# A change to a kernel

A Trainium2 kernel in Tile. Each change is traced through the code before it is run; then its result is given, and at the end why.

## The inputs

From the reference program:

~~~python
D_MODEL = 1024
BATCH = 1
SEQ = 512
DEPTH = 1
NORM_EPS = 1e-6
CHUNK = 128
N_BRANCHES = 2
GMLP_WIDTH = D_MODEL
GMLP_GROUPS = 8
GMLP_GROUP_DIM = GMLP_WIDTH // GMLP_GROUPS
SSM_EXPAND = 2
D_INNER = SSM_EXPAND * D_MODEL
HEAD_DIM = 64
N_SSM_HEADS = D_INNER // HEAD_DIM
N_SSM_GROUPS = 8
HEADS_PER_GROUP = N_SSM_HEADS // N_SSM_GROUPS
D_STATE = 128
CONV_WIDTH = 4
CONV_DIM = D_INNER + 2 * N_SSM_GROUPS * D_STATE
SSM_NORM_GROUP = D_INNER // N_SSM_GROUPS
D_FF = 4 * D_MODEL
IN_PROJ_DIM = 2 * GMLP_WIDTH + D_INNER + CONV_DIM + N_SSM_HEADS + N_BRANCHES * D_MODEL
_SPLITS = tuple(np.cumsum([2 * GMLP_WIDTH, D_INNER, CONV_DIM, N_SSM_HEADS]).tolist())
kernel_name = "hybrid_gmlp_ssd_gated_block"
_first_inputs = setup_inputs
_narrow_inputs = setup_inputs
~~~

The reference program's inputs, by name, type and shape:

~~~text
x: float32 [1, 512, 1024]
norm_mix_g: float32 [1, 1024]
w_in: float32 [1, 1024, 10272]
conv_w: float32 [1, 4, 1, 4096]
conv_b: float32 [1, 4096]
dt_bias: float32 [1, 32]
a_log: float32 [1, 32]
d_skip: float32 [1, 32]
ssm_norm_g: float32 [1, 2048]
v_norm_g: float32 [1, 1024]
v_norm_b: float32 [1, 1024]
w_spatial: float32 [1, 8, 128, 128]
b_spatial: float32 [1, 8, 128]
b_gates: float32 [1, 2048]
w_proj_a: float32 [1, 1024, 1024]
w_proj_b: float32 [1, 2048, 1024]
w_out: float32 [1, 1024, 1024]
norm_mlp_g: float32 [1, 1024]
w_mlp_up: float32 [1, 1024, 4096]
w_mlp_down: float32 [1, 4096, 1024]
norm_final_g: float32 [1024]
~~~

## The kernel

This version passes the check below.

~~~python
import heapq
from contextlib import ExitStack
import numpy as np
import concourse.bass as bass
import concourse.tile as tile
from concourse import mybir
from concourse._compat import with_exitstack
F32 = mybir.dt.float32
F32R = mybir.dt.float32r
AF = mybir.ActivationFunctionType
ALU = mybir.AluOpType
PSUM = bass.MemoryType.PSUM
DRAM = bass.MemoryType.DRAM
P = 128
T = 512
NT = T // P
DM = 1024
KD = DM // P
NH = 32
NG = 8
R = NH // NG
HD = 64
DFF = 4096
EPS = 1e-6
SA, SI, SB, SC = 8, 7, 8, 8
N2D = 10
WARM = 2, 0
PV_CONVW, PV_CONVB, PV_BG, PV_SSMG = 0, 128, 160, 176
PV_N = 192
SL = 1024
@with_exitstack
def block_kernel(ctx: ExitStack, tc: tile.TileContext, x, w_all, wspt, pvec, hvec, g_mix, g_mlp, g_fin, v_g, v_b,
                 b_sp, out):
    nc = tc.nc
    def pool(name, bufs=1, **kw):
        return tc.tile_pool(name=name, bufs=bufs, reuse_waits="tile", **kw)
    const = ctx.enter_context(pool("const"))
    wpool = ctx.enter_context(pool("wpool"))
    ps = ctx.enter_context(pool("ps", space=PSUM))
    dram = ctx.enter_context(pool("dram", space=DRAM))
    small = ctx.enter_context(pool("small"))
    dtp = ctx.enter_context(pool("dtp"))
    big = ctx.enter_context(pool("big"))
    ctx.enter_context(tc.manual_schedule(engines={mybir.EngineType.PE}))
    def acc_tile():
        return ps.tile([P, T], F32, tag="acc", name="acc", bufs=4)
    def sm_tile():
        return ps.tile([P, T], F32, tag="sm", name="sm", bufs=4)
    class Slabs:
        def __init__(self):
            self.ready, self.raws, self.loaded, self.made = [], [], 0, 0
            self.n = w_all.shape[0]
        def load(self):
            if self.loaded < self.n:
                raw = wpool.tile([P, SL], F32, tag="wraw", name="wraw", bufs=2)
                nc.sync.dma_start(raw, w_all[self.loaded])
                self.raws.append(raw)
                self.loaded += 1
        def make(self, lo_eng=None):
            if self.made == self.n:
                return
            if not self.raws:
                self.load()
            raw = self.raws.pop(0)
            hi = wpool.tile([P, SL], F32R, tag="whi", name="whi", bufs=4)
            lo = wpool.tile([P, SL], F32R, tag="wlo", name="wlo", bufs=4)
            nc.scalar.copy(hi, raw)
            (lo_eng or nc.vector).tensor_sub(lo, raw, hi.bitcast(F32))
            self.ready.append((hi, lo))
            self.made += 1
        def ahead(self, n):
            while len(self.ready) < n and self.made < self.n:
                self.make()
        def take(self, ahead=2):
            if not self.ready:
                self.make()
            s = self.ready.pop(0)
            self.ahead(ahead)
            return s
    slabs = Slabs()
    class Weave:
        def __init__(self):
            self.now, self.due, self.seq = 0.0, [], 0
        def at(self, delay, fn):
            heapq.heappush(self.due, (self.now + delay, self.seq, fn))
            self.seq += 1
        def step(self, d=1.0):
            self.now += d
            while self.due and self.due[0][0] <= self.now:
                heapq.heappop(self.due)[2]()
        def flush(self):
            while self.due:
                heapq.heappop(self.due)[2]()
    wv = Weave()
    def mm3(o, st, mv, first, last, d=1.0):
        nc.tensor.matmul(o, st[0], mv[1], start=first, stop=False)
        nc.tensor.matmul(o, st[1], mv[0], start=False, stop=False)
        nc.tensor.matmul(o, st[0], mv[0], start=False, stop=last)
        wv.step(d)
    def cut(pair, *idx):
        return tuple(a[(slice(None),) + idx] for a in pair)
    def wk(w, k, n=P):
        return cut(w, slice(k * n, (k + 1) * n))
    def tsl(t):
        return slice(t * P, (t + 1) * P)
    def tok_major(actT, evac, order="slabs"):
        accs = [acc_tile() for _ in range(NT)]
        def unit(t, kk, w):
            for j in range(2):
                k = 2 * kk + j
                mm3(accs[t], cut(actT, k, tsl(t)), wk(w, j, T), k == 0, k == KD - 1)
        if order == "slabs":
            for kk in range(4):
                w = slabs.take()
                for t in range(NT):
                    unit(t, kk, w)
                    if kk == 3:
                        evac(t, accs[t])
        else:
            w = slabs.take()
            for t in range(NT):
                unit(t, 0, w)
            ws = [slabs.take(0) for _ in range(3)]
            slabs.ahead(1)
            for t in range(NT):
                for kk in (1, 2, 3):
                    unit(t, kk, ws[kk - 1])
                evac(t, accs[t])
    def chan_major(actT, evac, n=1, ahead=2):
        for i in range(n):
            w = slabs.take(ahead)
            acc = acc_tile()
            for k in range(KD):
                mm3(acc, wk(w, k), cut(actT, k), k == 0, k == KD - 1)
            evac(i, acc)
    pv = const.tile([P, PV_N], F32, name="pv")
    hv = const.tile([P, 96], F32, name="hv")
    def rms_scale(ss):
        ms = small.tile([P, 1], F32, tag="rms_ms", name="rms_ms", bufs=4)
        nc.vector.tensor_scalar(ms, ss, 1.0 / DM, EPS, ALU.mult, ALU.add)
        rs = small.tile([P, 1], F32, tag="rms_rs", name="rms_rs", bufs=4)
        nc.gpsimd.tensor_tensor(rs, ms, mhalf[:, :1], ALU.pow)
        return rs
    def rms_norm(xt, gs, work):
        sq = work.tile([P, DM], F32, tag="rms_sq", name="rms_sq", bufs=1)
        ss = small.tile([P, 1], F32, tag="rms_ss", name="rms_ss", bufs=4)
        nc.scalar.activation(sq, xt, AF.Square, accum_out=ss)
        rs = rms_scale(ss)
        h = work.tile([P, DM], F32, tag="rms_h", name="rms_h", bufs=2)
        for b in range(2):
            hb = slice(b * T, (b + 1) * T)
            nc.vector.scalar_tensor_tensor(h[:, hb], xt[:, hb], rs, gs[b], ALU.mult, ALU.mult)
        return h
    def half_T(h, t, b, actT):
        pt = sm_tile()
        for j in range(4):
            nc.tensor.transpose(pt[:, tsl(j)], h[:, tsl(4 * b + j)], ident)
        ptv = pt.rearrange("p (j q) -> p j q", j=4)
        hi, lo = cut(actT, slice(4 * b, 4 * b + 4), tsl(t))
        nc.scalar.copy(hi, ptv)
        nc.vector.tensor_sub(lo, ptv, hi.bitcast(F32))
    def to_T(h, t, actT):
        for b in range(2):
            half_T(h, t, b, actT)
    ht_cm = pool("htp")
    htp = ht_cm.__enter__()
    hT = tuple(htp.tile([P, KD, T], F32R, name=n) for n in ("hTh", "hTl"))
    mA = big.tile([P, KD, T], F32, tag="big", name="mA")
    NC = NT * NH
    dt, ddt, ecs, cdec, cs = (dtp.tile([P, NT, NH], F32, name=n) for n in ("dt", "ddt", "ecs", "cdec", "cs"))
    csd = dram.tile([NT, NH, P], F32, name="csd")
    def flat(a):
        return a.rearrange("p t h -> p (t h)")
    ya_cm = pool("ya")
    yap = ya_cm.__enter__()
    yA = tuple(yap.tile([P, KD, T], F32R, name=n) for n in ("yah", "yal"))
    gm_cm = pool("gm")
    gm = gm_cm.__enter__()
    v = gm.tile([P, NT, DM], F32, name="v")
    ph0_cm = pool("ph0")
    ph0 = ph0_cm.__enter__()
    grow = ph0.tile([1, DM], F32, name="grow")
    xts = [ph0.tile([P, DM], F32, tag="xt", name="xt", bufs=4) for _ in range(NT)]
    halves = [slice(0, T), slice(T, DM)]
    with tc.manual_schedule():
        nc.scalar.dma_start(grow, g_mix[None, :])
        def load_x(t, parts=1):
            for b in range(parts):
                hb = slice(b * DM // parts, (b + 1) * DM // parts)
                nc.sync.dma_start(xts[t][:, hb], x[t * P:(t + 1) * P, hb])
        raws = [wpool.tile([P, SL], F32, tag="wraw", name="wraw", bufs=2) for _ in range(2)]
        load_x(0, 2)
        load_x(1)
        for i in range(2):
            for b in range(2):
                nc.sync.dma_start(raws[i][:, halves[b]], w_all[i, :, halves[b]])
        load_x(2)
        load_x(3)
        nc.sync.dma_start(hv, hvec.partition_broadcast(P))
        slabs.loaded = slabs.made = 2
        ones = const.tile([P, P], F32, name="ones")
        nc.gpsimd.memset(ones, 1.0)
        ident = const.tile([P, P], F32, name="ident")
        nc.gpsimd.affine_select(ident, ones, pattern=[[-1, P]], base=0, channel_multiplier=1,
                                compare_op=ALU.is_equal, fill=0.0)
        mhalf = const.tile([P, 4], F32, name="mhalf")
        nc.gpsimd.memset(mhalf, -0.5)
        triu = const.tile([P, P], F32, name="triu")
        nc.gpsimd.affine_select(triu, ones, pattern=[[1, P]], base=0, channel_multiplier=-1,
                                compare_op=ALU.is_ge, fill=0.0)
        warm = acc_tile()
        def keep_warm(n):
            for _ in range(n):
                nc.tensor.matmul(warm[:, :P], ident, ident, start=True, stop=True)
        keep_warm(WARM[0])
        gps = []
        for b in range(2):
            gp = sm_tile()
            nc.tensor.matmul(gp, ones[0:1, :], grow[:, halves[b]], start=True, stop=True)
            gps.append(gp)
        keep_warm(WARM[1])
        hs, rs = [], []
        sq = ph0.tile([P, DM], F32, tag="rms_sq", name="rms_sq", bufs=1)
        parts = [tuple(wpool.tile([P, SL], F32R, tag=n, name=n, bufs=4) for n in ("whi", "wlo")) for _ in range(2)]
        def square(t, n=1):
            ss = [small.tile([P, 1], F32, tag="rms_ss", name="rms_ss", bufs=4) for _ in range(n)]
            for b in range(n):
                hb = slice(b * DM // n, (b + 1) * DM // n)
                nc.scalar.activation(sq[:, hb], xts[t][:, hb], AF.Square, accum_out=ss[b])
            if n == 2:
                nc.vector.tensor_add(ss[0], ss[0], ss[1])
            rs.append(rms_scale(ss[0]))
        def gain(t):
            h = ph0.tile([P, DM], F32, tag="rms_h", name="rms_h", bufs=2)
            for b in range(2):
                nc.vector.scalar_tensor_tensor(h[:, halves[b]], xts[t][:, halves[b]], rs[t], gps[b], ALU.mult, ALU.mult)
            hs.append(h)
        def part(i, b, eng):
            if eng is None:
                nc.scalar.copy(parts[i][0][:, b], raws[i][:, b])
            else:
                eng.tensor_sub(parts[i][1][:, b], raws[i][:, b], parts[i][0][:, b].bitcast(F32))
        accs = [acc_tile() for _ in range(NT)]
        def vstep(t, k):
            w = cut(parts[k // 2], halves[k % 2])
            st = cut(hT, k, tsl(t))
            for i, (a, b) in enumerate(((0, 0), (1, 0), (0, 1))):
                nc.tensor.matmul(accs[t], st[a], w[b], start=k == 0 and i == 0, stop=False)
            wv.step()
        def hi_part(i, b):
            part(i, halves[b], None)
        def lo_part(i, b, eng):
            part(i, halves[b], eng)
        square(0, 2)
        gain(0)
        square(1)
        hi_part(0, 0)
        half_T(hs[0], 0, 0, hT)
        lo_part(0, 0, nc.gpsimd)
        hi_part(0, 1)
        half_T(hs[0], 0, 1, hT)
        lo_part(0, 1, nc.gpsimd)
        vstep(0, 0)
        vstep(0, 1)
        gain(1)
        for b in range(2):
            hi_part(1, b)
        lo_part(1, 0, nc.vector)
        lo_part(1, 1, nc.gpsimd)
        square(2)
        to_T(hs[1], 1, hT)
        vstep(0, 2)
        vstep(0, 3)
        gain(2)
        square(3)
        for k in range(2):
            vstep(1, k)
        to_T(hs[2], 2, hT)
        for k in range(2, 4):
            vstep(1, k)
        gain(3)
        for k in range(2):
            vstep(2, k)
        to_T(hs[3], 3, hT)
        for k in range(2, 4):
            vstep(2, k)
        slabs.make()
        slabs.make()
        for k in range(4):
            vstep(3, k)
    def vunit(t, kk, w):
        for j in range(2):
            k = 2 * kk + j
            mm3(accs[t], cut(hT, k, tsl(t)), wk(w, j, T), k == 0, k == KD - 1)
    for kk in (2, 3):
        w = slabs.take()
        for t in range(NT):
            vunit(t, kk, w)
            if kk == 3:
                nc.scalar.activation(v[:, t, 0:T], accs[t], AF.Gelu)
    ph0_cm.__exit__(None, None, None)
    nc.sync.dma_start(pv, pvec)
    dtw_cm = pool("dtw")
    dtw = dtw_cm.__enter__()
    xr = dtw.tile([P, NT, NH], F32, name="dt_x")
    da = dtw.tile([P, NT, NH], F32, name="dt_da")
    def dt_evac(_, acc):
        dtT = dtw.tile([NH, T], F32, name="dtT")
        nc.scalar.copy(dtT, acc[0:NH, :])
        def token_major():
            tp = sm_tile()
            for t in range(NT):
                nc.tensor.transpose(tp[:, t * NH:(t + 1) * NH], dtT[:, tsl(t)], ident[0:NH, 0:NH])
            nc.vector.tensor_tensor(xr, tp[:, :NC].rearrange("p (t h) -> p t h", t=NT),
                                    hv[:, None, 0:32].broadcast_to([P, NT, NH]), ALU.add)
            xf = flat(xr)
            ax, e, d, u, u2, q = (dtw.tile([P, NC], F32, name=f"dt_{i}") for i in range(6))
            nc.vector.scalar_tensor_tensor(ax, xf, -1.0, xf, ALU.mult, ALU.max)
            nc.scalar.activation(e, ax, AF.Exp, scale=-1.0)
            aexp = dtw.tile([P, NH], F32, name="dt_a")
            nc.scalar.activation(aexp, hv[:, 32:64], AF.Exp)
            nc.vector.tensor_scalar_add(d, e, 2.0)
            nc.vector.reciprocal(d, d)
            nc.vector.tensor_mul(u, e, d)
            nc.vector.tensor_mul(u2, u, u)
            nc.vector.tensor_scalar_mul(q, u2, 1.0 / 15.0)
            for m in (13, 11, 9, 7, 5, 3):
                nc.vector.scalar_tensor_tensor(q, q, 1.0 / m, u2, ALU.add, ALU.mult)
            nc.vector.scalar_tensor_tensor(q, q, 1.0, u, ALU.add, ALU.mult)
            nc.vector.tensor_scalar_max(xf, xf, 0.0)
            nc.vector.scalar_tensor_tensor(flat(dt), q, 2.0, xf, ALU.mult, ALU.add)
            nc.vector.tensor_tensor(da, dt, aexp[:, None, :].broadcast_to([P, NT, NH]), ALU.mult)
            nc.vector.tensor_scalar_mul(flat(da), flat(da), -1.0)
        def cumulate():
            cps = sm_tile()
            nc.tensor.matmul(cps[:, 0:NC], triu, flat(da), start=True, stop=True)
            nc.tensor.matmul(cps[:, NC:2 * NC], ones, flat(da), start=True, stop=True)
            nc.vector.tensor_copy(flat(cs), cps[:, 0:NC])
            nc.scalar.activation(flat(ecs), cps[:, 0:NC], AF.Exp)
            nc.scalar.activation(flat(cdec), cps[:, NC:2 * NC], AF.Exp)
            nc.vector.tensor_sub(flat(ddt), cps[:, NC:2 * NC], flat(cs))
            nc.scalar.activation(flat(ddt), flat(ddt), AF.Exp)
            nc.vector.tensor_mul(flat(ddt), flat(ddt), flat(dt))
        def store():
            tps = sm_tile()
            nc.tensor.transpose(tps[:, 0:P], flat(cs), ident)
            csT = dtw.tile([P, P], F32, name="csT")
            nc.vector.tensor_copy(csT, tps[:, 0:P])
            nc.sync.dma_start(csd.rearrange("t h l -> (t h) l"), csT)
        wv.at(4, token_major)
        wv.at(26, cumulate)
        wv.at(34, store)
    chan_major(hT, dt_evac)
    gm2_cm = pool("gm2")
    gm2 = gm2_cm.__enter__()
    wsp = gm2.tile([P, NG, P], F32, name="wsp")
    nc.sync.dma_start(wsp, wspt)
    nc.gpsimd.tensor_tensor(wsp, wsp, triu[:, None, :].broadcast_to([P, NG, P]), ALU.mult)
    bsp = gm2.tile([P, NG, P], F32, name="bsp")
    nc.sync.dma_start(bsp, b_sp.partition_broadcast(P))
    vgb = gm2.tile([P, DM], F32, name="vgb")
    nc.sync.dma_start(vgb, v_g.partition_broadcast(P))
    vbb = gm2.tile([P, DM], F32, name="vbb")
    nc.sync.dma_start(vbb, v_b.partition_broadcast(P))
    def v_evac(t, acc):
        nc.scalar.activation(v[:, t, T:2 * T], acc, AF.Gelu)
        st = small.tile([P, 2, 6], F32, tag="bnst", name="bnst", bufs=2)
        for i in range(2):
            nc.vector.bn_stats(st[:, i, :], v[:, t, i * T:(i + 1) * T])
        mv = small.tile([P, 2], F32, tag="bnmv", name="bnmv", bufs=2)
        nc.vector.bn_aggr(mv, st.rearrange("p a b -> p (a b)"))
        rs = small.tile([P, 1], F32, tag="bnrs", name="bnrs", bufs=2)
        nc.vector.tensor_scalar_add(mv[:, 1:2], mv[:, 1:2], EPS)
        nc.gpsimd.tensor_tensor(rs, mv[:, 1:2], mhalf[:, :1], ALU.pow)
        nc.vector.scalar_tensor_tensor(v[:, t, :], v[:, t, :], mv[:, 0:1], vgb, ALU.subtract, ALU.mult)
        nc.vector.scalar_tensor_tensor(v[:, t, :], v[:, t, :], rs, vbb, ALU.mult, ALU.add)
    tok_major(hT, v_evac)
    def ga_evac(n, acc):
        nc.scalar.activation(mA[:, n, :], acc, AF.Sigmoid, bias=pv[:, PV_BG + n:PV_BG + n + 1])
    chan_major(hT, ga_evac, KD)
    wv.flush()
    for g in range(NG):
        s = gm.tile([P, NT, P], F32, tag="s", name="s", bufs=2)
        def mix(g=g, s=s):
            sp = sm_tile()
            for t in range(NT):
                nc.tensor.matmul(sp[:, tsl(t)], v[:, t, tsl(g)], wsp[:, g, :], start=True, stop=True)
            nc.vector.tensor_tensor(s, sp.rearrange("p (t q) -> p t q", t=NT),
                                    bsp[:, g:g + 1, :].broadcast_to([P, NT, P]), ALU.add)
        def u_evac(_, acc, g=g, s=s):
            u = gm.tile([P, T], F32, tag="u", name="u", bufs=2)
            nc.scalar.activation(u, acc, AF.Gelu)
            sf = s.rearrange("p t q -> p (t q)")
            nc.vector.tensor_mul(sf, sf, u)
            nc.scalar.copy(yA[0][:, g, :], sf)
            nc.vector.tensor_sub(yA[1][:, g, :], sf, yA[0][:, g, :].bitcast(F32))
        wv.at(2, mix)
        chan_major(hT, u_evac)
    gm2_cm.__exit__(None, None, None)
    dtw_cm.__exit__(None, None, None)
    gm_cm.__exit__(None, None, None)
    def pa_evac(n, acc):
        nc.vector.tensor_mul(mA[:, n, :], acc, mA[:, n, :])
    chan_major(yA, pa_evac, KD)
    ya_cm.__exit__(None, None, None)
    ybp_cm = pool("ybp")
    ybp = ybp_cm.__enter__()
    yB = tuple(ybp.tile([P, KD, T], F32R, name=n) for n in ("yBh", "yBl"))
    pB = ybp.tile([P, KD, T], F32, name="pB")
    sd_cm = pool("ssd")
    sd = sd_cm.__enter__()
    zcur = {}
    def z_pair(gp):
        zs = sd.tile([P, NT, T], F32, tag="zs", name="zs", bufs=1)
        zcur[gp] = zs
        def z_evac(t, acc):
            nc.scalar.activation(zs[:, t, :], acc, AF.Silu)
        tok_major(hT, z_evac)
    def xbc(g):
        xc = sd.tile([P, 4, T], F32, tag="xc", name="xc", bufs=2)
        def conv(i, acc):
            ct = (2 * g, 2 * g + 1, 16 + g, 24 + g)[i]
            cw = pv[:, PV_CONVW + 4 * ct:PV_CONVW + 4 * ct + 4]
            cv = sd.tile([P, T], F32, tag="cv", name="cv", bufs=2)
            nc.scalar.activation(cv, acc, AF.Identity, scale=cw[:, 3:4], bias=pv[:, PV_CONVB + ct:PV_CONVB + ct + 1])
            for s_ in (1, 2, 3):
                nc.vector.scalar_tensor_tensor(cv[:, s_:], acc[:, :T - s_], cw[:, 3 - s_:4 - s_], cv[:, s_:],
                                               ALU.mult, ALU.add)
            nc.scalar.activation(xc[:, i, :], cv, AF.Silu)
        chan_major(hT, conv, 4)
        return xc
    def ssd(g, xc, last_delay=None):
        h0, h1 = R * g, R * (g + 1)
        st = {}
        def bc(a, c):
            return a[:, c, h0:h1].unsqueeze(2).broadcast_to([P, R, HD])
        def r4(a):
            return a.rearrange("p (r d) -> p r d", r=R)
        def stage_a(c):
            if c == 0:
                st["yg"] = sd.tile([P, NT, 256], F32, tag="yg", name="yg", bufs=2)
                st["ss"] = small.tile([P, NT], F32, tag="yss", name="yss", bufs=2)
            cl = tsl(c)
            csb = sd.tile([P, R, P], F32, tag="csb", name="csb", bufs=2)
            nc.sync.dma_start(csb, csd[c, h0:h1, :].partition_broadcast(P))
            sx = sm_tile()
            nc.tensor.matmul(sx[:, 3 * P:4 * P], xc[:, 2, cl], xc[:, 3, cl], start=True, stop=True)
            for i in range(3):
                nc.tensor.transpose(sx[:, tsl(i)], xc[:, i, cl], ident)
            lm = sd.tile([P, R, P], F32, tag="lm", name="lm", bufs=2)
            for r in range(R):
                nc.vector.tensor_scalar(lm[:, r, :], csb[:, r, :], cs[:, c, h0 + r:h0 + r + 1], 0.0,
                                        ALU.subtract, ALU.min)
            lmf = lm.rearrange("p r q -> p (r q)")
            nc.scalar.activation(lmf, lmf, AF.Exp)
            xb = sd.tile([P, 3 * P], F32, tag="xb", name="xb", bufs=2)
            nc.scalar.copy(xb, sx[:, 0:3 * P])
            xb4 = r4(xb[:, 0:256])
            cbm = sd.tile([P, P], F32, tag="cbm", name="cbm", bufs=2)
            nc.vector.tensor_mul(cbm, sx[:, 3 * P:4 * P], triu)
            nc.vector.tensor_tensor(lm, lm, cbm[:, None, :].broadcast_to([P, R, P]), ALU.mult)
            xdt = sd.tile([P, R, HD], F32, tag="xdt", name="xdt", bufs=2)
            nc.gpsimd.tensor_tensor(xdt, xb4, bc(dt, c), ALU.mult)
            if c < NT - 1:
                xdd = sd.tile([P, R, HD], F32, tag="xdd", name="xdd", bufs=2)
                nc.gpsimd.tensor_tensor(xdd, xb4, bc(ddt, c), ALU.mult)
            else:
                xdd = None
            xD = sd.tile([P, 256], F32, tag="xD", name="xD", bufs=2)
            nc.gpsimd.tensor_tensor(r4(xD), xb4, hv[:, 64 + h0:64 + h1].unsqueeze(2).broadcast_to([P, R, HD]), ALU.mult)
            st[c] = lm, xb, xdt, xdd, xD
        def stage_b(c):
            lm, xb, xdt, xdd, xD = st.pop(c)
            yp = sm_tile()
            hs = st.get("hs")
            if c < NT - 1:
                stp = sm_tile()
                nc.tensor.matmul(stp[:, 0:256], xb[:, 256:384], xdd.rearrange("p r d -> p (r d)"), start=True, stop=True)
                hn = sd.tile([P, 256], F32, tag="hs", name="hs", bufs=2)
                if c == 0:
                    nc.vector.tensor_copy(hn, stp[:, 0:256])
                else:
                    nc.vector.tensor_tensor(r4(hn), r4(hs), bc(cdec, c), ALU.mult)
                    nc.vector.tensor_add(hn, hn, stp[:, 0:256])
                st["hs"] = hn
            if c > 0:
                nc.tensor.matmul(yp[:, 256:512], xc[:, 3, tsl(c)], hs, start=True, stop=True)
            for r in range(R):
                nc.tensor.matmul(yp[:, r * HD:(r + 1) * HD], lm[:, r, :], xdt[:, r, :], start=True, stop=True)
            yv = st["yg"][:, c, :]
            if c > 0:
                nc.vector.tensor_tensor(r4(yv), r4(yp[:, 256:512]), bc(ecs, c), ALU.mult)
                nc.gpsimd.tensor_tensor(xD, xD, yv, ALU.add)
            nc.vector.tensor_add(yv, yp[:, 0:256], xD)
            nc.vector.tensor_mul(yv, yv, zcur[g // 2][:, c, (g % 2) * 256:(g % 2) * 256 + 256])
            sq = sd.tile([P, 256], F32, tag="ysq", name="ysq", bufs=1)
            nc.scalar.activation(sq, yv, AF.Square, accum_out=st["ss"][:, c:c + 1])
            if c == NT - 1:
                ss = st["ss"]
                rs = small.tile([P, NT], F32, tag="yrs", name="yrs", bufs=2)
                nc.vector.tensor_scalar(ss, ss, 1.0 / 256, EPS, ALU.mult, ALU.add)
                nc.gpsimd.tensor_tensor(rs, ss, mhalf, ALU.pow)
                for c_ in range(NT):
                    nc.vector.tensor_scalar_mul(st["yg"][:, c_, :], st["yg"][:, c_, :], rs[:, c_:c_ + 1])
        def stage_c(j):
            tp = sm_tile()
            for c in range(NT):
                nc.tensor.transpose(tp[:, tsl(c)], st["yg"][:, c, tsl(j)], ident)
            i = 2 * g + j
            sg = pv[:, PV_SSMG + i:PV_SSMG + i + 1]
            hi, lo = cut(yB, i % KD)
            nc.scalar.activation(hi, tp, AF.Copy, scale=sg)
            nc.vector.scalar_tensor_tensor(lo, tp, sg, hi.bitcast(F32), ALU.mult, ALU.subtract)
        for c in range(NT):
            wv.at(SA + SI * c, lambda c=c: stage_a(c))
            wv.at(SA + SI * c + SB, lambda c=c: stage_b(c))
        for j in range(2):
            wv.at(last_delay or SA + SI * 3 + SB + SC + j, lambda j=j: stage_c(j))
    def pb1_evac(n, acc):
        nc.scalar.copy(pB[:, n, :], acc)
    for g in range(NG):
        xc = xbc(g)
        if g % 2 == 0:
            z_pair(g // 2)
        ssd(g, xc, last_delay=KD * KD + 2 if g == 4 else None)
        if g == 4:
            chan_major(yB, pb1_evac, KD)
    def gb_evac(n, acc):
        sg = sd.tile([P, T], F32, tag="cv", name="sgb", bufs=2)
        nc.scalar.activation(sg, acc, AF.Sigmoid, bias=pv[:, PV_BG + KD + n:PV_BG + KD + n + 1])
        nc.vector.tensor_mul(pB[:, n, :], pB[:, n, :], sg)
        nc.vector.tensor_add(mA[:, n, :], mA[:, n, :], pB[:, n, :])
        nc.vector.tensor_copy(pB[:, n, :], sg)
    chan_major(hT, gb_evac, KD)
    wv.flush()
    sd_cm.__exit__(None, None, None)
    mg_cm = pool("mg", side="right")
    mg = mg_cm.__enter__()
    mg_t = tuple(mg.tile([P, KD, T], F32R, name=n) for n in ("mh", "ml"))
    def pb2_evac(n, acc):
        m = mg.tile([P, T], F32, tag="m", name="m", bufs=2)
        nc.vector.tensor_mul(m, acc, pB[:, n, :])
        nc.vector.tensor_add(m, m, mA[:, n, :])
        hi, lo = cut(mg_t, n)
        nc.scalar.copy(hi, m)
        nc.vector.tensor_sub(lo, m, hi.bitcast(F32))
    chan_major(yB, pb2_evac, KD)
    x1 = big.tile([P, NT, DM], F32, tag="big", name="x1")
    for t in range(NT):
        nc.sync.dma_start(x1[:, t, :], x[t * P:(t + 1) * P, :])
    def res_evac(nh):
        def evac(t, acc):
            xs = x1[:, t, nh * T:(nh + 1) * T]
            nc.vector.tensor_add(xs, acc, xs)
        return evac
    ybp_cm.__exit__(None, None, None)
    ht_cm.__exit__(None, None, None)
    tok_major(mg_t, res_evac(0))
    n2 = ctx.enter_context(pool("n2"))
    gbc = n2.tile([P, DM], F32, name="gbc2")
    nc.sync.dma_start(gbc, g_mlp.partition_broadcast(P))
    gfb = n2.tile([P, DM], F32, name="gfb")
    nc.sync.dma_start(gfb, g_fin.partition_broadcast(P))
    h2T = tuple(n2.tile([P, KD, T], F32R, name=n) for n in ("h2h", "h2l"))
    def n2_evac(t, acc):
        res_evac(1)(t, acc)
        h = rms_norm(x1[:, t, :], (gbc[:, 0:T], gbc[:, T:DM]), n2)
        wv.at(N2D, lambda: to_T(h, t, h2T))
    tok_major(mg_t, n2_evac, order="tokens")
    mg_cm.__exit__(None, None, None)
    mp_cm = pool("mlp")
    mp = mp_cm.__enter__()
    for qd in range(4):
        aT = tuple(mp.tile([P, KD, T], F32R, tag=n, name=n, bufs=1) for n in ("ah", "al"))
        def up_evac(n, acc):
            r_ = mp.tile([P, T], F32, tag="relu", name="relu", bufs=2)
            nc.scalar.activation(r_, acc, AF.Relu)
            nc.vector.tensor_mul(r_, r_, r_)
            hi, lo = cut(aT, n)
            nc.scalar.copy(hi, r_)
            nc.vector.tensor_sub(lo, r_, hi.bitcast(F32))
        if qd == 0:
            ws = [slabs.take(0) for _ in range(4)]
            accs = [acc_tile() for _ in range(4)]
            for hf in range(2):
                hc = slice(hf * 256, (hf + 1) * 256)
                for n in range(4):
                    for k in range(KD):
                        mm3(accs[n][:, hc], wk(ws[n], k), cut(h2T, k, hc), k == 0, k == KD - 1, d=0.5)
                    if hf == 1:
                        up_evac(n, accs[n])
                        slabs.ahead(min(n + 1, 2))
            chan_major(h2T, lambda i, acc: up_evac(4 + i, acc), 4)
        else:
            chan_major(h2T, up_evac, KD)
        if qd < 3:
            for nh in range(2):
                tok_major(aT, res_evac(nh))
    ss = [small.tile([P, 1], F32, tag="fss", name="fss", bufs=8) for _ in range(2 * NT)]
    def fin(nh):
        def evac(t, acc):
            res_evac(nh)(t, acc)
            xs = x1[:, t, nh * T:(nh + 1) * T]
            sq = n2.tile([P, DM], F32, tag="rms_sq", name="rms_sq", bufs=1)
            nc.scalar.activation(sq[:, 0:T], xs, AF.Square, accum_out=ss[2 * t + nh])
            if nh == 0:
                nc.vector.tensor_mul(xs, xs, gfb[:, 0:T])
                return
            nc.vector.tensor_add(ss[2 * t], ss[2 * t], ss[2 * t + 1])
            rs = rms_scale(ss[2 * t])
            o = n2.tile([P, DM], F32, tag="rms_h", name="rms_h", bufs=2)
            nc.scalar.activation(o[:, 0:T], x1[:, t, 0:T], AF.Copy, scale=rs)
            nc.sync.dma_start(out[t * P:(t + 1) * P, 0:T], o[:, 0:T])
            nc.vector.scalar_tensor_tensor(o[:, T:DM], xs, rs, gfb[:, T:DM], ALU.mult, ALU.mult)
            nc.sync.dma_start(out[t * P:(t + 1) * P, T:DM], o[:, T:DM])
        return evac
    tok_major(aT, fin(0))
    tok_major(aT, fin(1), order="tokens")
    mp_cm.__exit__(None, None, None)
def _stationary(w):
    k, n = w.shape
    return w.reshape(k // P, P, n // P, P).transpose(2, 1, 0, 3).reshape(n // P, P, k)
def _moving(w):
    k, n = w.shape
    return w.reshape(k // 256, 2, P, n // T, T).transpose(3, 0, 2, 1, 4).reshape(n // T, k // 256, P, SL)
def _layout(x, norm_mix_g, w_in, conv_w, conv_b, dt_bias, a_log, d_skip, ssm_norm_g, v_norm_g, v_norm_b,
            w_spatial, b_spatial, b_gates, w_proj_a, w_proj_b, w_out, norm_mlp_g, w_mlp_up, w_mlp_down, norm_final_g):
    w = w_in[0]
    uv, z, xbc, dt, gates = np.split(w, [2048, 4096, 8192, 8224], axis=1)
    mv = _moving(uv[:, 1024:])
    mz = _moving(z)
    xt = _stationary(xbc)
    gt = _stationary(gates)
    dtw = np.zeros((P, KD, P), dt.dtype)
    dtw[:, :, :NH] = dt.reshape(KD, P, NH).transpose(1, 0, 2)
    stream = [mv[0], dtw.reshape(1, P, SL), mv[1], gt[:8], _stationary(uv[:, :1024]), _stationary(w_proj_a[0])]
    for g in range(NG):
        stream.append(xt[[2 * g, 2 * g + 1, 16 + g, 24 + g]])
        if g % 2 == 0:
            stream.append(mz[g // 2])
        if g == 4:
            stream.append(_stationary(w_proj_b[0][:1024]))
    stream += [gt[8:], _stationary(w_proj_b[0][1024:])]
    mo = _moving(w_out[0])
    up = _stationary(w_mlp_up[0])
    stream += [mo[0], mo[1]]
    for qd in range(4):
        dn = _moving(w_mlp_down[0][1024 * qd:1024 * (qd + 1)])
        stream += [up[8 * qd:8 * qd + 8], dn[0], dn[1]]
    cw = conv_w[0, :, 0, :].reshape(4, 32, P).transpose(2, 1, 0).reshape(P, 128)
    pvec = np.concatenate([cw, conv_b[0].reshape(32, P).T, b_gates[0].reshape(16, P).T,
                           ssm_norm_g[0].reshape(16, P).T], axis=1)
    return {
        "x": x[0],
        "w_all": np.concatenate(stream, axis=0),
        "wspt": w_spatial[0].transpose(2, 0, 1),
        "pvec": pvec,
        "hvec": np.concatenate([dt_bias[0], a_log[0], d_skip[0]]),
        "g_mix": norm_mix_g[0], "g_mlp": norm_mlp_g[0], "g_fin": norm_final_g,
        "v_g": v_norm_g[0], "v_b": v_norm_b[0], "b_sp": b_spatial[0],
    }
def kernel(**inputs):
    import concourse.bacc as bacc
    from concourse.bass_utils import run_bass_kernel_spmd
    host = {k: np.ascontiguousarray(v) for k, v in _layout(**{k: np.asarray(v) for k, v in inputs.items()}).items()}
    nc = bacc.Bacc("TRN2", target_bir_lowering=False, num_devices=1)
    args = [nc.dram_tensor(f"in_{k}", a.shape, mybir.dt.from_np(a.dtype), kind="ExternalInput").ap()
            for k, a in host.items()]
    args.append(nc.dram_tensor("out_0", (T, DM), F32, kind="ExternalOutput").ap())
    with tile.TileContext(nc) as tc:
        block_kernel(tc, *args)
    r = run_bass_kernel_spmd(nc, [{f"in_{k}": a for k, a in host.items()}], core_ids=[0])
    return np.asarray(r.results[0]["out_0"]).reshape(1, T, DM)
~~~

## The check

Each version is built for the chip and then run in the instruction-level simulator with its race detector on. The run must end, and the outputs must be finite and agree with the reference within bounds. A version can fail by a data race, a semaphore race, a deadlock, NaN or inf, wrong values, a read of memory that it has not written, or a refusal by the build. The simulator fills memory that was never written with NaN and refuses most reads of bytes that still belong to an earlier tile. Tile gives a tile its slot at its first write; tiles of one tag take their slots in the order in which the code first writes them, while other ready work may be reordered; a deadlock over slots is found when the kernel is built.

## Change 1, to the kernel above

~~~diff
--- before.py
+++ after.py
@@ -28,8 +28,10 @@
 PV_CONVW, PV_CONVB, PV_BG, PV_SSMG = 0, 128, 160, 176
 PV_N = 192
 SL = 1024
+VW = 352
+NV = 12
 @with_exitstack
-def block_kernel(ctx: ExitStack, tc: tile.TileContext, x, w_all, wspt, pvec, hvec, g_mix, g_mlp, g_fin, v_g, v_b,
+def block_kernel(ctx: ExitStack, tc: tile.TileContext, x, w_v, w_all, wspt, pvec, hvec, g_mix, g_mlp, g_fin, v_g, v_b,
                  b_sp, out):
     nc = tc.nc
     def pool(name, bufs=1, **kw):
@@ -49,11 +51,15 @@
     class Slabs:
         def __init__(self):
             self.ready, self.raws, self.loaded, self.made = [], [], 0, 0
-            self.n = w_all.shape[0]
+            self.n = NV + w_all.shape[0]
         def load(self):
             if self.loaded < self.n:
                 raw = wpool.tile([P, SL], F32, tag="wraw", name="wraw", bufs=2)
-                nc.sync.dma_start(raw, w_all[self.loaded])
+                if self.loaded < NV:
+                    raw = raw[:, :2 * VW]
+                    nc.sync.dma_start(raw, w_v[self.loaded])
+                else:
+                    nc.sync.dma_start(raw, w_all[self.loaded - NV])
                 self.raws.append(raw)
                 self.loaded += 1
         def make(self, lo_eng=None):
@@ -62,8 +68,9 @@
             if not self.raws:
                 self.load()
             raw = self.raws.pop(0)
-            hi = wpool.tile([P, SL], F32R, tag="whi", name="whi", bufs=4)
-            lo = wpool.tile([P, SL], F32R, tag="wlo", name="wlo", bufs=4)
+            n = raw.shape[-1]
+            hi = wpool.tile([P, SL], F32R, tag="whi", name="whi", bufs=4)[:, :n]
+            lo = wpool.tile([P, SL], F32R, tag="wlo", name="wlo", bufs=4)[:, :n]
             nc.scalar.copy(hi, raw)
             (lo_eng or nc.vector).tensor_sub(lo, raw, hi.bitcast(F32))
             self.ready.append((hi, lo))
@@ -103,12 +110,12 @@
         return cut(w, slice(k * n, (k + 1) * n))
     def tsl(t):
         return slice(t * P, (t + 1) * P)
-    def tok_major(actT, evac, order="slabs"):
-        accs = [acc_tile() for _ in range(NT)]
+    def tok_major(actT, evac, order="slabs", n=T):
+        accs = [acc_tile()[:, :n] for _ in range(NT)]
         def unit(t, kk, w):
             for j in range(2):
                 k = 2 * kk + j
-                mm3(accs[t], cut(actT, k, tsl(t)), wk(w, j, T), k == 0, k == KD - 1)
+                mm3(accs[t], cut(actT, k, tsl(t)), wk(w, j, n), k == 0, k == KD - 1, n / T)
         if order == "slabs":
             for kk in range(4):
                 w = slabs.take()
@@ -167,7 +174,7 @@
     hT = tuple(htp.tile([P, KD, T], F32R, name=n) for n in ("hTh", "hTl"))
     mA = big.tile([P, KD, T], F32, tag="big", name="mA")
     NC = NT * NH
-    dt, ddt, ecs, cdec, cs = (dtp.tile([P, NT, NH], F32, name=n) for n in ("dt", "ddt", "ecs", "cdec", "cs"))
+    dt, ddt, ecs, cdec, ncs = (dtp.tile([P, NT, NH], F32, name=n) for n in ("dt", "ddt", "ecs", "cdec", "ncs"))
     csd = dram.tile([NT, NH, P], F32, name="csd")
     def flat(a):
         return a.rearrange("p t h -> p (t h)")
@@ -189,11 +196,12 @@
                 hb = slice(b * DM // parts, (b + 1) * DM // parts)
                 nc.sync.dma_start(xts[t][:, hb], x[t * P:(t + 1) * P, hb])
         raws = [wpool.tile([P, SL], F32, tag="wraw", name="wraw", bufs=2) for _ in range(2)]
+        vh = [slice(0, VW), slice(VW, 2 * VW)]
         load_x(0, 2)
         load_x(1)
         for i in range(2):
             for b in range(2):
-                nc.sync.dma_start(raws[i][:, halves[b]], w_all[i, :, halves[b]])
+                nc.sync.dma_start(raws[i][:, vh[b]], w_v[i, :, vh[b]])
         load_x(2)
         load_x(3)
         nc.sync.dma_start(hv, hvec.partition_broadcast(P))
@@ -240,17 +248,17 @@
                 nc.scalar.copy(parts[i][0][:, b], raws[i][:, b])
             else:
                 eng.tensor_sub(parts[i][1][:, b], raws[i][:, b], parts[i][0][:, b].bitcast(F32))
-        accs = [acc_tile() for _ in range(NT)]
+        accs = [acc_tile()[:, :VW] for _ in range(NT)]
         def vstep(t, k):
-            w = cut(parts[k // 2], halves[k % 2])
+            w = cut(parts[k // 2], vh[k % 2])
             st = cut(hT, k, tsl(t))
             for i, (a, b) in enumerate(((0, 0), (1, 0), (0, 1))):
                 nc.tensor.matmul(accs[t], st[a], w[b], start=k == 0 and i == 0, stop=False)
-            wv.step()
+            wv.step(VW / T)
         def hi_part(i, b):
-            part(i, halves[b], None)
+            part(i, vh[b], None)
         def lo_part(i, b, eng):
-            part(i, halves[b], eng)
+            part(i, vh[b], eng)
         square(0, 2)
         gain(0)
         square(1)
@@ -288,31 +296,24 @@
         slabs.make()
         for k in range(4):
             vstep(3, k)
-    def vunit(t, kk, w):
-        for j in range(2):
-            k = 2 * kk + j
-            mm3(accs[t], cut(hT, k, tsl(t)), wk(w, j, T), k == 0, k == KD - 1)
-    for kk in (2, 3):
-        w = slabs.take()
-        for t in range(NT):
-            vunit(t, kk, w)
-            if kk == 3:
-                nc.scalar.activation(v[:, t, 0:T], accs[t], AF.Gelu)
     ph0_cm.__exit__(None, None, None)
     nc.sync.dma_start(pv, pvec)
     dtw_cm = pool("dtw")
     dtw = dtw_cm.__enter__()
     xr = dtw.tile([P, NT, NH], F32, name="dt_x")
     da = dtw.tile([P, NT, NH], F32, name="dt_da")
-    def dt_evac(_, acc):
-        dtT = dtw.tile([NH, T], F32, name="dtT")
-        nc.scalar.copy(dtT, acc[0:NH, :])
-        def token_major():
-            tp = sm_tile()
-            for t in range(NT):
-                nc.tensor.transpose(tp[:, t * NH:(t + 1) * NH], dtT[:, tsl(t)], ident[0:NH, 0:NH])
-            nc.vector.tensor_tensor(xr, tp[:, :NC].rearrange("p (t h) -> p t h", t=NT),
-                                    hv[:, None, 0:32].broadcast_to([P, NT, NH]), ALU.add)
+    cs = dtw.tile([P, NT, NH], F32, name="cs")
+    for kk in (2, 3):
+        w = slabs.take()
+        for t in range(NT):
+            for j in range(2):
+                k = 2 * kk + j
+                mm3(accs[t], cut(hT, k, tsl(t)), wk(w, j, VW), k == 0, k == KD - 1, VW / T)
+            if kk == 3:
+                nc.scalar.activation(v[:, t, 0:VW - NH], accs[t][:, NH:VW], AF.Gelu)
+                nc.vector.tensor_add(xr[:, t, :], accs[t][:, 0:NH], hv[:, 0:NH])
+    def dt_side():
+        def softplus():
             xf = flat(xr)
             ax, e, d, u, u2, q = (dtw.tile([P, NC], F32, name=f"dt_{i}") for i in range(6))
             nc.vector.scalar_tensor_tensor(ax, xf, -1.0, xf, ALU.mult, ALU.max)
@@ -336,6 +337,7 @@
             nc.tensor.matmul(cps[:, 0:NC], triu, flat(da), start=True, stop=True)
             nc.tensor.matmul(cps[:, NC:2 * NC], ones, flat(da), start=True, stop=True)
             nc.vector.tensor_copy(flat(cs), cps[:, 0:NC])
+            nc.vector.tensor_scalar_mul(flat(ncs), flat(cs), -1.0)
             nc.scalar.activation(flat(ecs), cps[:, 0:NC], AF.Exp)
             nc.scalar.activation(flat(cdec), cps[:, NC:2 * NC], AF.Exp)
             nc.vector.tensor_sub(flat(ddt), cps[:, NC:2 * NC], flat(cs))
@@ -347,10 +349,10 @@
             csT = dtw.tile([P, P], F32, name="csT")
             nc.vector.tensor_copy(csT, tps[:, 0:P])
             nc.sync.dma_start(csd.rearrange("t h l -> (t h) l"), csT)
-        wv.at(4, token_major)
-        wv.at(26, cumulate)
-        wv.at(34, store)
-    chan_major(hT, dt_evac)
+        softplus()
+        wv.at(20, cumulate)
+        wv.at(28, store)
+    dt_side()
     gm2_cm = pool("gm2")
     gm2 = gm2_cm.__enter__()
     wsp = gm2.tile([P, NG, P], F32, name="wsp")
@@ -363,7 +365,7 @@
     vbb = gm2.tile([P, DM], F32, name="vbb")
     nc.sync.dma_start(vbb, v_b.partition_broadcast(P))
     def v_evac(t, acc):
-        nc.scalar.activation(v[:, t, T:2 * T], acc, AF.Gelu)
+        nc.scalar.activation(v[:, t, DM - VW:DM], acc, AF.Gelu)
         st = small.tile([P, 2, 6], F32, tag="bnst", name="bnst", bufs=2)
         for i in range(2):
             nc.vector.bn_stats(st[:, i, :], v[:, t, i * T:(i + 1) * T])
@@ -374,7 +376,10 @@
         nc.gpsimd.tensor_tensor(rs, mv[:, 1:2], mhalf[:, :1], ALU.pow)
         nc.vector.scalar_tensor_tensor(v[:, t, :], v[:, t, :], mv[:, 0:1], vgb, ALU.subtract, ALU.mult)
         nc.vector.scalar_tensor_tensor(v[:, t, :], v[:, t, :], rs, vbb, ALU.mult, ALU.add)
-    tok_major(hT, v_evac)
+    def v_mid(t, acc):
+        nc.scalar.activation(v[:, t, VW - NH:2 * VW - NH], acc, AF.Gelu)
+    tok_major(hT, v_mid, n=VW)
+    tok_major(hT, v_evac, n=VW)
     def ga_evac(n, acc):
         nc.scalar.activation(mA[:, n, :], acc, AF.Sigmoid, bias=pv[:, PV_BG + n:PV_BG + n + 1])
     chan_major(hT, ga_evac, KD)
@@ -436,9 +441,19 @@
             return a[:, c, h0:h1].unsqueeze(2).broadcast_to([P, R, HD])
         def r4(a):
             return a.rearrange("p (r d) -> p r d", r=R)
+        def two(a, n, tag, bufs):
+            hi, lo = (sd.tile([P, n], F32R, tag=tag + x_, name=tag + x_, bufs=bufs) for x_ in "hl")
+            nc.scalar.copy(hi, a)
+            nc.vector.tensor_sub(lo, a, hi.bitcast(F32))
+            return hi, lo
+        def mm3s(o, a, b):
+            nc.tensor.matmul(o, a[0], b[1], start=True, stop=False)
+            nc.tensor.matmul(o, a[1], b[0], start=False, stop=False)
+            nc.tensor.matmul(o, a[0], b[0], start=False, stop=True)
         def stage_a(c):
             if c == 0:
-                st["yg"] = sd.tile([P, NT, 256], F32, tag="yg", name="yg", bufs=2)
+                st["cT"] = two(xc[:, 3, :], T, "cT", 1)
+                st["yg"] = sd.tile([P, NT, 256], F32, tag="yg", name="yg", bufs=1)
                 st["ss"] = small.tile([P, NT], F32, tag="yss", name="yss", bufs=2)
             cl = tsl(c)
             csb = sd.tile([P, R, P], F32, tag="csb", name="csb", bufs=2)
@@ -449,33 +464,31 @@
                 nc.tensor.transpose(sx[:, tsl(i)], xc[:, i, cl], ident)
             lm = sd.tile([P, R, P], F32, tag="lm", name="lm", bufs=2)
             for r in range(R):
-                nc.vector.tensor_scalar(lm[:, r, :], csb[:, r, :], cs[:, c, h0 + r:h0 + r + 1], 0.0,
-                                        ALU.subtract, ALU.min)
-            lmf = lm.rearrange("p r q -> p (r q)")
-            nc.scalar.activation(lmf, lmf, AF.Exp)
-            xb = sd.tile([P, 3 * P], F32, tag="xb", name="xb", bufs=2)
-            nc.scalar.copy(xb, sx[:, 0:3 * P])
-            xb4 = r4(xb[:, 0:256])
-            cbm = sd.tile([P, P], F32, tag="cbm", name="cbm", bufs=2)
-            nc.vector.tensor_mul(cbm, sx[:, 3 * P:4 * P], triu)
-            nc.vector.tensor_tensor(lm, lm, cbm[:, None, :].broadcast_to([P, R, P]), ALU.mult)
+                nc.scalar.activation(lm[:, r, :], csb[:, r, :], AF.Exp, bias=ncs[:, c, h0 + r:h0 + r + 1])
+            nc.gpsimd.affine_select(lm, lm, pattern=[[0, R], [1, P]], base=0, channel_multiplier=-1,
+                                    compare_op=ALU.is_ge, fill=0.0)
+            xb = sd.tile([P, 256], F32, tag="xb", name="xb", bufs=2)
+            nc.scalar.copy(xb, sx[:, 0:256])
+            xb4 = r4(xb)
+            nc.vector.tensor_tensor(lm, lm, sx[:, None, 3 * P:4 * P].broadcast_to([P, R, P]), ALU.mult)
+            if c < NT - 1:
+                bT = two(sx[:, 2 * P:3 * P], P, "bT", 2)
             xdt = sd.tile([P, R, HD], F32, tag="xdt", name="xdt", bufs=2)
             nc.gpsimd.tensor_tensor(xdt, xb4, bc(dt, c), ALU.mult)
             if c < NT - 1:
-                xdd = sd.tile([P, R, HD], F32, tag="xdd", name="xdd", bufs=2)
-                nc.gpsimd.tensor_tensor(xdd, xb4, bc(ddt, c), ALU.mult)
-            else:
-                xdd = None
+                xdd = sd.tile([P, 256], F32, tag="xdd", name="xdd", bufs=1)
+                nc.gpsimd.tensor_tensor(r4(xdd), xb4, bc(ddt, c), ALU.mult)
+                st["s", c] = bT, two(xdd, 256, "xdd2", 2)
             xD = sd.tile([P, 256], F32, tag="xD", name="xD", bufs=2)
             nc.gpsimd.tensor_tensor(r4(xD), xb4, hv[:, 64 + h0:64 + h1].unsqueeze(2).broadcast_to([P, R, HD]), ALU.mult)
-            st[c] = lm, xb, xdt, xdd, xD
+            st[c] = lm, xdt, xD
         def stage_b(c):
-            lm, xb, xdt, xdd, xD = st.pop(c)
+            lm, xdt, xD = st.pop(c)
             yp = sm_tile()
             hs = st.get("hs")
             if c < NT - 1:
                 stp = sm_tile()
-                nc.tensor.matmul(stp[:, 0:256], xb[:, 256:384], xdd.rearrange("p r d -> p (r d)"), start=True, stop=True)
+                mm3s(stp[:, 0:256], *st["s", c])
                 hn = sd.tile([P, 256], F32, tag="hs", name="hs", bufs=2)
                 if c == 0:
                     nc.vector.tensor_copy(hn, stp[:, 0:256])
@@ -484,7 +497,9 @@
                     nc.vector.tensor_add(hn, hn, stp[:, 0:256])
                 st["hs"] = hn
             if c > 0:
-                nc.tensor.matmul(yp[:, 256:512], xc[:, 3, tsl(c)], hs, start=True, stop=True)
+                mm3s(yp[:, 256:512], cut(st["cT"], tsl(c)), st["h2"])
+            if c < NT - 1:
+                st["h2"] = two(hn, 256, "hs2", 2)
             for r in range(R):
                 nc.tensor.matmul(yp[:, r * HD:(r + 1) * HD], lm[:, r, :], xdt[:, r, :], start=True, stop=True)
             yv = st["yg"][:, c, :]
@@ -493,8 +508,7 @@
                 nc.gpsimd.tensor_tensor(xD, xD, yv, ALU.add)
             nc.vector.tensor_add(yv, yp[:, 0:256], xD)
             nc.vector.tensor_mul(yv, yv, zcur[g // 2][:, c, (g % 2) * 256:(g % 2) * 256 + 256])
-            sq = sd.tile([P, 256], F32, tag="ysq", name="ysq", bufs=1)
-            nc.scalar.activation(sq, yv, AF.Square, accum_out=st["ss"][:, c:c + 1])
+            nc.scalar.activation(xD, yv, AF.Square, accum_out=st["ss"][:, c:c + 1])
             if c == NT - 1:
                 ss = st["ss"]
                 rs = small.tile([P, NT], F32, tag="yrs", name="yrs", bufs=2)
@@ -627,13 +641,12 @@
             w_spatial, b_spatial, b_gates, w_proj_a, w_proj_b, w_out, norm_mlp_g, w_mlp_up, w_mlp_down, norm_final_g):
     w = w_in[0]
     uv, z, xbc, dt, gates = np.split(w, [2048, 4096, 8192, 8224], axis=1)
-    mv = _moving(uv[:, 1024:])
+    vd = np.concatenate([dt, uv[:, 1024:]], axis=1)
+    wv = vd.reshape(KD // 2, 2, P, 3, VW).transpose(3, 0, 2, 1, 4).reshape(NV, P, 2 * VW)
     mz = _moving(z)
     xt = _stationary(xbc)
     gt = _stationary(gates)
-    dtw = np.zeros((P, KD, P), dt.dtype)
-    dtw[:, :, :NH] = dt.reshape(KD, P, NH).transpose(1, 0, 2)
-    stream = [mv[0], dtw.reshape(1, P, SL), mv[1], gt[:8], _stationary(uv[:, :1024]), _stationary(w_proj_a[0])]
+    stream = [gt[:8], _stationary(uv[:, :1024]), _stationary(w_proj_a[0])]
     for g in range(NG):
         stream.append(xt[[2 * g, 2 * g + 1, 16 + g, 24 + g]])
         if g % 2 == 0:
@@ -652,6 +665,7 @@
                            ssm_norm_g[0].reshape(16, P).T], axis=1)
     return {
         "x": x[0],
+        "w_v": wv,
         "w_all": np.concatenate(stream, axis=0),
         "wspt": w_spatial[0].transpose(2, 0, 1),
         "pvec": pvec,
~~~

### Trace

1. Hunks in order.
- `VW = 352`, `NV = 12` and a new input `w_v`; `Slabs.load` picks `w_v` or `w_all`, and `make` slices hi/lo (tags `wraw`, `whi`, `wlo`).
- `tok_major` gains `n`; the accumulators become `[:, :n]` of one bank.
- `ncs` replaces `cs` in `dtp`; `cs` moves to `dtw`.
- The prologue uses `vh` column ranges; dt comes out of columns 0:32 of the first chunk; `dtT` and its transposes go.
- `cumulate` and `store` move to delays 20 and 28; `v_mid` is added.
- SSD: `two` and `mm3s` are added, with tags `cTh/l`, `bTh/l`, `xdd2h/l`, `hs2h/l`; `yg` goes to 1 buffer, `xdd` to 1, `xb` to 256 columns; `cbm` and `ysq` go. The `ALU.min` clamp is replaced by a plain Exp and an `affine_select`.
- `_layout` builds `w_v` and shortens `stream`.

2. Host layout. `vd` is 32 + 1024 = 1056 = 3 × 352 columns. The reshape to (4, 2, 128, 3, 352) and `transpose(3, 0, 2, 1, 4)` give (3, 4, 128, 2, 352), so 12 slabs of [128, 704], chunk-major and then kk. The dict order x, w_v, w_all matches the signature.

3. Slab stream. The prologue loads w_v 0 and 1, with `slabs.loaded = slabs.made = 2`. The two `make()` calls load 2 and 3, taken by `for kk in (2, 3)`. `v_mid` takes 4..7 and `v_evac` 8..11. Index 12 reads `w_all[0]`, which is `gt[:8]`, used by `ga_evac`. The stream matches its consumers.

4. Are unwritten bytes read in partly filled slabs? The raw DMA writes 704 columns; `n = raw.shape[-1]` is 704; `wk(w, j, n)` reads 0:352 and 352:704. In the prologue, `vh` covers the same two ranges for DMA, split and `vstep`. No read passes column 704.

5. Columns of v. The first chunk writes v 0:320 from `accs[t][:, NH:VW]`, `v_mid` writes 320:672, and `v_evac` writes 672:1024 before `bn_stats`. Full coverage. dt reads columns 0:32 with tokens on partitions, so `xr[:, t, :]` needs no transpose, and `hv[:, 0:NH]` is the bias. ScalarE and VectorE both read that bank; the Trainium skill's PSUM page makes such a pair a collision if simultaneous, and the framework's bank tracking orders same-bank accesses by two engines.

6. Accumulation flags. `vstep` opens at k 0 with `start`; k 4..7 pass `k == 0` false and close at 7. Each bank holds one group of 352 fp32 columns, 1408 bytes, under 2048.

7. Does anything still read `cs` after `dtw` exits? `stage_a` now reads `ncs`, in `dtp`, written in `cumulate`. `cumulate` and `store` run by `wv.flush()` before the g loop at the latest: `v_mid` advances 32 × 0.6875 = 22, so cumulate fires at 20 and store at 28 inside `v_evac`. `softplus()` is emitted earlier, so `da` has its writer. `cs` has no later reader, and `csd` is stored before the first `csb` load.

8. Early `ph0_cm.__exit__`: no ph0 tile is used by the moved kk 2,3 loop, which reads `hT`, slabs and `hv`. Closed.

9. `yg` with one buffer, on the PE order. Relative to `ssd(g)`, a(c) falls at 8, 15, 22, 29, b(c) at 16, 23, 30, 37, and c at 45, 46. For even g the next `ssd` comes 32 steps later (four slabs of 8), so a(0) of g+1 is at 40, before stage_c of g. Could the slot block PE? The `tile()` call is at 40, but the first write is `nc.vector.tensor_add(yv, ...)` in b(0), at 48. The transposes at 45 and 46 precede b(0)'s matmuls. For g = 4 stage_c is at 66 and the next b(0) at 64 + 32 + 16 = 112. For odd g the gap is 64. No cycle.

10. `cT` with one buffer is written at once in a(0), at 40. Its last reader is b(3) of the previous group, at 37, emitted earlier on PE. The spare is three steps and it holds. The last case g = 7 has no successor.

11. `bT` and `xdd2`, two buffers: a(0) and a(1) at 8 and 15, freed by b(0) at 16 before a(2) at 22. The next group begins at 40, after b(2) at 30. `xdd` is consumed in its own stage by `two`. `hs2`: b(1) reads the pair from b(0), then writes its own; b(2) likewise; b(3) reads that of b(2) and writes none. `hn` exists whenever `two(hn, ...)` runs. Two slots suffice.

12. Matmul contents. `cut(st["cT"], tsl(c))` is [state, 128 tokens] as the old `xc[:, 3, tsl(c)]` was; `bT` is the transpose in sx columns 256:384, formerly `xb[:, 256:384]`. `mm3s` closes its group on `yp[:, 256:512]` before the r matmuls with `start=True` clear the bank's bits; cleared bits leave the finished data intact, as the skill's PSUM page states. All new fp32r operands are written by `nc.scalar.copy` or `tensor_sub` into F32R tiles.

13. New operand legality. `affine_select` on GpSimd touches `lm`, in SBUF. `lm` times `sx[:, None, ...]` has one PSUM input. `two(sx[...])` uses ScalarE and VectorE, again one PSUM input. The Square into `xD` follows its last reader, the `tensor_add` into `yv`.

14. The mask. Pattern `[[0, R], [1, P]]` with multiplier -1 keeps q - p >= 0, the same region as `triu`. There cs is non-increasing, so the removed `min` was inactive apart from rounding. Outside it the exponent is positive and grows with up to 127 steps of dt·A; above about 88 Exp gives inf. Does that inf travel? `fill=0.0` replaces rather than multiplies, and it sits before the product with sx, so the matmul sees 0. An inf in an intermediate is possible only if the inputs are large enough; the bodies of the input generators are not printed.

15. Space in the SSD phase, in bytes per partition. const about 2704, wpool 8192 + 32768 = 40960, small with 32-byte padding 1024, dtp 2560, big 16384, htp 32768, ybp 49152: 145552. sd: zs 8192, xc 16384, cv 4096, yg 4096, cT 4096, csb 4096, lm 4096, xb 2048, bT 2048, xdt 2048, xdd 1024, xdd2 4096, xD 2048, hs 2048, hs2 4096: 64512. The total is about 210,060 against about 212,800, leaving about 2,700. Tight, but it fits.

16. Are the sm banks enough? Tag `sm` keeps four; a(c) takes one and b(c) at most two. The sx release now waits for the VectorE product behind `affine_select`, Exp and the `csb` DMA. None of those waits on a later PE instruction, so the wait ends.

17. Weighing. No certain fault was met. The riskiest new access is the unclamped Exp, closed for values by `fill=0.0` ahead of the product; what remains is an inf counted on the way. Second is the single-buffer `yg`, closed by its first write at step 48 after the transposes at 46. Third is the margin of about 2,700 bytes. The forecast is that the version will pass.

Verdict before the run: it passes the check (chance of passing: 77 in 100).

### Result

The version produced NaN or inf.

~~~text
NonfiniteError: dt.float32@csb_1921_set:[[512, 128], [1, 128]]_acted has 5143 nonfinite elements, 31.390380859375%
~~~

## Trying a fix

Step 14 raised this inf. The message's `csb_1921_set`, `[[512, 128], [1, 128]]` and `_acted` fit one per-head Exp of `csb`; 5143 of 16384 elements is its 31.39 %, below the diagonal's 8128. The mask must precede Exp, filling with a large negative finite value.

~~~diff
--- before.py
+++ after.py
@@ -464,8 +464,8 @@
                 nc.tensor.transpose(sx[:, tsl(i)], xc[:, i, cl], ident)
             lm = sd.tile([P, R, P], F32, tag="lm", name="lm", bufs=2)
+            nc.gpsimd.affine_select(lm, csb, pattern=[[0, R], [1, P]], base=0, channel_multiplier=-1,
+                                    compare_op=ALU.is_ge, fill=-1e30)
             for r in range(R):
-                nc.scalar.activation(lm[:, r, :], csb[:, r, :], AF.Exp, bias=ncs[:, c, h0 + r:h0 + r + 1])
-            nc.gpsimd.affine_select(lm, lm, pattern=[[0, R], [1, P]], base=0, channel_multiplier=-1,
-                                    compare_op=ALU.is_ge, fill=0.0)
+                nc.scalar.activation(lm[:, r, :], lm[:, r, :], AF.Exp, bias=ncs[:, c, h0 + r:h0 + r + 1])
             xb = sd.tile([P, 256], F32, tag="xb", name="xb", bufs=2)
             nc.scalar.copy(xb, sx[:, 0:256])
~~~

Masked entries reach Exp as about -1e30 and become 0; kept entries have q >= p, where the cumulative sum does not rise, so their exponent is at most zero apart from rounding. The product then reads finite values. No tile, bank or byte is added, and nothing in the new order waits on later TensorE work. The remaining risk is a second fault in the split SSD matmuls that this stop hid, which seems small. Chance of passing: 88 in 100.

The patched version passed the check.

The run confirms that these lines stay finite and that no second fault stops the version; the patched version was not run on a chip. The patch cures the fault and keeps the change's use of `ncs` as the Exp bias. One word is too strong: "The mask must precede Exp". A cap of the argument at 0.0 before Exp, with the zero-filling select left after it, would also keep the values finite.

## Why change 1 failed

The deciding rule is the check's "NaN or inf", which the message shows applied to an intermediate: a nonfinite result of an activation (`_acted`) fails, even if it is overwritten later. Before the change, `ALU.subtract, ALU.min` against 0.0 capped the argument of Exp.

On a chip, the failing version's `fill=0.0` would likely replace each inf before any product, so only the checker objects. This was not run.

The trace in hindsight. Step 14 went wrong in its weighing. It found the unclamped Exp and the overflow above about 88, then asked whether the inf would travel and answered with "`fill=0.0` replaces rather than multiplies". The check asks something else, namely whether an inf arises in the activation's result at all. Step 17 repeated the mistake with "closed for values", leaving the inf as a remainder.

The trace rightly called the removed `min` "inactive apart from rounding" for q >= p, but did not say that on the other side it was the working protection. The passing kernel kept Exp at or below 1 there and then multiplied by the masked `cbm`. That purpose was visible in the deleted `ALU.subtract, ALU.min` lines. The decay sizes are not printed, but nothing printed bounds the sum of up to 127 terms of dt times `aexp` below 88, so the risk should have led the forecast.

The space total in step 15 and the step counts in steps 9 to 11 hold, and the patched version, which leaves those tiles and delays alone, passed.

To carry over. When a change removes a clamp before Exp and the mask comes only after Exp, bound the exponent over the masked elements too. If the check rejects inf in intermediates, a later select does not help.
